# A change to a kernel

A Trainium2 kernel in Tile. Each change is traced through the code before it is run; then its result is given, and at the end why.

## The inputs

From the reference program:

~~~python
D_MODEL = 1024
BATCH = 1
SEQ = 512
DEPTH = 2
HEAD_DIM = 128
N_MEM_TOK = 256
MEM_HEADS = 4
MEM_W = MEM_HEADS * HEAD_DIM
A_GROUPS = ((128, 1), (512, 4), (2048, 16))
N_A_GROUPS = len(A_GROUPS)
A_HEADS = 8
A_W = A_HEADS * HEAD_DIM
B_Q_HEADS = 8
B_KV_HEADS = 2
B_GROUP = B_Q_HEADS // B_KV_HEADS
B_W = B_Q_HEADS * HEAD_DIM
B_KV_W = B_KV_HEADS * HEAD_DIM
MIX_W = A_W
BRANCH_W = MIX_W + MEM_W
IN_A = 3 * N_A_GROUPS * A_W + MEM_W + BRANCH_W
IN_B = B_W + 2 * B_KV_W + MEM_W + BRANCH_W
ROPE_THETA = 500000.0
ROT_DIM_A = HEAD_DIM // 4
AXIAL_THETA = 10000.0
GRID_W = 64
Q_BLOCK = 128
EPS = 1e-6
N_A = (DEPTH + 1) // 2
N_B = DEPTH // 2
kernel_name = 'hybrid_dilated_axial_gqa_encoder'
_drawn_inputs = setup_inputs
def setup_inputs(seed: int = 0) -> dict:
    key = jax.random.key(seed)
    ks = jax.random.split(key, 16)
    nrm = jax.random.normal
    f32 = jnp.float32
    return {
        'x': nrm(ks[0], (BATCH, SEQ, D_MODEL), f32),
        'mem': nrm(ks[1], (BATCH, N_MEM_TOK, D_MODEL), f32),
        'norm_g': 1.0 + 0.01 * nrm(ks[2], (DEPTH, D_MODEL), f32),
        'mem_norm_g': 1.0 + 0.01 * nrm(ks[3], (DEPTH, D_MODEL), f32),
        'w_mem_kv': nrm(ks[4], (DEPTH, D_MODEL, 2 * MEM_W), f32) * D_MODEL ** -0.5,
        'mem_qn_g': 1.0 + 0.01 * nrm(ks[5], (DEPTH, HEAD_DIM), f32),
        'mem_kn_g': 1.0 + 0.01 * nrm(ks[6], (DEPTH, HEAD_DIM), f32),
        'w_out': nrm(ks[7], (DEPTH, BRANCH_W, D_MODEL), f32) * BRANCH_W ** -0.5,
        'w_in_a': nrm(ks[8], (N_A, D_MODEL, IN_A), f32) * D_MODEL ** -0.5,
        'qn_a': 1.0 + 0.01 * nrm(ks[9], (N_A, N_A_GROUPS, HEAD_DIM), f32),
        'kn_a': 1.0 + 0.01 * nrm(ks[10], (N_A, N_A_GROUPS, HEAD_DIM), f32),
        'w_in_b': nrm(ks[11], (N_B, D_MODEL, IN_B), f32) * D_MODEL ** -0.5,
        'qn_b': 1.0 + 0.01 * nrm(ks[12], (N_B, HEAD_DIM), f32),
        'kn_b': 1.0 + 0.01 * nrm(ks[13], (N_B, HEAD_DIM), f32),
    }
def setup_inputs(seed=0):
    import zlib
    import numpy as np
    out = dict(_drawn_inputs(seed))
    spreads = {}
    factors = {'norm_g': 8.0,
     'mem_norm_g': 8.0,
     'mem_qn_g': 8.0,
     'mem_kn_g': 8.0,
     'qn_a': 8.0,
     'kn_a': 8.0,
     'qn_b': 8.0,
     'kn_b': 8.0}
    for name, (base, spread) in spreads.items():
        noise = np.random.default_rng([zlib.crc32(name.encode()), seed]).standard_normal(out[name].shape)
        drawn = base * np.exp(spread * noise) if base else spread * noise
        out[name] = __import__('jax').numpy.asarray(drawn.astype(out[name].dtype))
    for name, factor in factors.items():
        out[name] = (out[name] * factor).astype(out[name].dtype)
    return out
~~~

## The kernel

This version passes the check below. Parts that the changes do not touch are left out, as marked.

~~~python
import math
from contextlib import ExitStack
import numpy as np
import concourse.bass as bass
import concourse.tile as tile
from concourse import mybir
from concourse._compat import with_exitstack
F32 = mybir.dt.float32
F32R = mybir.dt.float32r
AF = mybir.ActivationFunctionType
ALU = mybir.AluOpType
AX = mybir.AxisListType
PSUM = bass.MemoryType.PSUM
DRAM = bass.MemoryType.DRAM
D, S, NM = 1024, 512, 256
EPS = 1e-6
QS = 128 ** -0.5
TCKW = {}
NBIG, NM4, NS2, SCRATCH = 7, 22, 14, 2048
RING, LEAD = 4, 2
BULK, ACTIVE = 2, 2
Y = [3, 2, 2, 2, 3, 2, 2, 1, 1, 1]
PLAN = ["T2"] * 2 + ["W1"] + ["W2"] * 9 + ["W1"] * 3 + ["O"] * 2 + ["T2"] * 2 + ["T4"] * 7 + ["O"] * 2
KEEP = {"T2": 6, "T4": 3, "O": 4, "W1": 8, "W2": 10}
class Driver:
    def __init__(self):
        self.slot = 0
        self.urgent = []
        self.bulk = []
        self.after = []
    def spawn(self, gen, delay=0):
        self.urgent.append([self.slot + delay, gen])
    def later(self, gen, delay=0):
        self.bulk.append([self.slot + delay, gen])
    def late(self, f):
        self.after.append(f)
    def _step(self, q, t):
        try:
            t[0] = self.slot + max(1, next(t[1]))
        except StopIteration:
            q.remove(t)
    def tick(self, bulk=None):
        self.slot += 1
        for t in list(self.urgent):
            if t[0] <= self.slot:
                self._step(self.urgent, t)
        n = bulk or BULK
        for t in self.bulk[:ACTIVE]:
            if n and t[0] <= self.slot:
                self._step(self.bulk, t)
                n -= 1
        for f in self.after:
            f()
        self.after = []
    def drain(self):
        while self.urgent or self.bulk:
            self.tick(ACTIVE)
@with_exitstack
def trunk_kernel(ctx: ExitStack, tc: tile.TileContext, x, mem, wall, norm_g, mem_norm_g, gcol,
                 qn_a, kn_a, qn_b, kn_b, ident_d, mask_d, tab_a, tab_b, out):
    nc = tc.nc
    V, A, G, T = nc.vector, nc.scalar, nc.gpsimd, nc.tensor
    pool = ctx.enter_context(tc.tile_pool(name="pool", bufs=1))
    small = ctx.enter_context(tc.tile_pool(name="small", bufs=6))
    psum = ctx.enter_context(tc.tile_pool(name="psum", bufs=4, space=PSUM))
    dram = ctx.enter_context(tc.tile_pool(name="dram", bufs=4, space=DRAM))
    ctx.enter_context(tc.manual_schedule())
    drv = Driver()
    def big(dt=F32, name="big"):
        return pool.tile([128, 2048], dt, tag="big", name=name, bufs=NBIG)
    def m4(dt=F32, name="m4"):
        return pool.tile([128, 1024], dt, tag="m4", name=name, bufs=NM4)
    def s2(dt=F32, name="s2"):
        return pool.tile([128, 512], dt, tag="s2", name=name, bufs=NS2)
    def pj(name="pj"):
        return psum.tile([128, 512], F32, tag="pj", name=name, bufs=4)
    def at(name="at"):
        return psum.tile([128, 512], F32, tag="at", name=name, bufs=4)
    def sm(n, name):
        return small.tile([128, n], F32, tag="sm%d" % n, name=name)
    def split(hi, lo, src, act=True):
        if act:
            A.copy(hi, src)
        else:
            V.tensor_copy(hi, src)
        V.tensor_tensor(lo, src, hi.bitcast(F32), ALU.subtract)
    def mm3(o, lh, ll, rh, rl, start, stop):
        T.matmul(o, lh, rh, start=start, stop=False, skip_group_check=True)
        T.matmul(o, lh, rl, start=False, stop=False, skip_group_check=True)
        T.matmul(o, ll, rh, start=False, stop=stop, skip_group_check=True)
    ORDER = ("21", "11", "T1", "T2", "22", "T3", "T4")
    SUMS = {"T1": ("12", "11", None), "T2": ("22", "T1", "T1"), "T3": ("22", "12", "12"), "T4": ("21", "T2", "21")}
    GROUPS = {"T2": (2, 2), "T4": (2, 4), "O": (3, 4)}
    class Weights:
        def __init__(self):
            self.items, self.last, self.need, self.allocs, self.sums = [], [], [], [], []
            d = g = 0
            for c, kind in enumerate(PLAN):
                base = len(self.items)
                if kind in GROUPS:
                    units, nb = GROUPS[kind]
                    for u in range(units):
                        for x in (2 * u, 2 * u + 1):
                            self.items.append((c, "P", x))
                            self.last.append(g + (u + 1) * nb - 1)
                            self.allocs.append(((c, "P", x), d, kind))
                            d += 1
                        self.need += [base + 2 * u + 2] * nb
                    g += units * nb
                else:
                    n = 1 if kind == "W1" else 2
                    for i, k in enumerate(ORDER):
                        for x in range(n):
                            self.items.append((c, k, x))
                            self.last.append(g)
                            self.need.append(len(self.items))
                            g += 1
                    a = []
                    for k in ("21", "11", "12", "22"):
                        for x in range(n):
                            a.append(((c, k, x), d, kind))
                            d += 1
                    if n == 2:
                        a.insert(6, ((c, "T1", 0), None, kind))
                        a.insert(8, ((c, "T1", 1), None, kind))
                    else:
                        a += [((c, k, 0), None, kind) for k in ("T1", "T2")]
                    self.allocs += a
                    for k in ("T1", "T2", "T3", "T4"):
                        for x in range(n):
                            s, t, o = SUMS[k]
                            o = None if n == 1 and k == "T2" else o
                            self.sums.append(((c, k, x), (c, s, x), (c, t, x), o and (c, o, x)))
            assert d == wall.shape[0], (d, wall.shape)
            self.g = -1
            self.live = 0
            self.tile, self.left, self.at = {}, {}, {}
            self.n_hi = self.n_lo = self.taken = 0
            self.op, self.hi_at, self.lo_done = [], [], set()
            self.is_item = set(self.items)
            self.users = {}
            for k in self.items:
                self.users[k] = self.users.get(k, 0) + 1
            for _, s, t, o in self.sums:
                self.users[s] = self.users.get(s, 0) + 1
                self.users[t] = self.users.get(t, 0) + 1
            self.root = {}
            for k, _, _, o in self.sums:
                if o:
                    r = self.root.get(o, o)
                    self.root[k] = r
                    self.users[r] += self.users[k]
        def use(self, key):
            r = self.root.get(key, key)
            self.users[r] -= 1
            if not self.users[r]:
                self.live -= 1
        def alloc(self):
            key, d, kind = self.allocs.pop(0)
            self.live += 1
            self.tile[key] = m4(name="wl")
            self.at[key] = self.g
            return key, d
        def dma(self):
            while self.allocs and self.allocs[0][1] is not None and self.live < KEEP[self.allocs[0][2]]:
                key, d = self.alloc()
                nc.sync.dma_start(self.tile[key], wall[d])
        def ripe(self, key, force):
            return key in self.tile and (force or self.g - self.at[key] >= (LEAD if key[1][0] != "T" else 1))
        def sum(self, force=False, want=None):
            for n, (key, s, t, o) in enumerate(self.sums[:12]):
                if want and key != want:
                    continue
                if not (self.ripe(s, force) and self.ripe(t, force)):
                    continue
                if o is None and (self.allocs[0][0] != key or self.live >= KEEP[self.allocs[0][2]]):
                    continue
                if o in self.is_item and o not in self.lo_done:
                    continue
                if key[1] == "T3" and (key[0], "T1", key[2]) not in self.at:
                    continue
                if o is None:
                    self.alloc()
                else:
                    self.tile[key] = self.tile[o]
                    self.at[key] = self.g
                G.tensor_tensor(self.tile[key], self.tile[s], self.tile[t], ALU.subtract)
                self.use(s)
                self.use(t)
                self.sums.pop(n)
                return True
            return False
        def hi(self, force=False):
            i = self.n_hi
            if i >= len(self.items) or not self.ripe(self.items[i], force):
                return False
            if i >= RING and self.last[i - RING] > self.g:
                return False
            self.n_hi += 1
            wh = pool.tile([128, 1024], F32R, tag="wh", name="wh", bufs=RING)
            wo = pool.tile([128, 1024], F32R, tag="wo", name="wo", bufs=RING)
# ... lines 202 to 205 left out
        def lo(self):
# ... lines 207 to 211 left out
            self.use(self.items[i])
        def ready(self, n):
            while self.n_lo < n:
                if self.n_hi == self.n_lo:
                    key = self.items[self.n_hi]
                    if key not in self.tile:
                        self.dma()
                    if key not in self.tile:
                        assert self.sum(True, key), (self.g, key)
                    assert self.hi(True), (self.g, key)
                self.lo()
# ... lines 223 to 231 left out
        def take(self):
            assert self.n_lo > self.taken, (self.g, self.taken)
            self.taken += 1
            return self.op[self.taken - 1]
    W = Weights()
    def chunk(units, nb, group, evac):
        ps = [None] * nb
        for u in range(units):
            w = []
            for h, l in (W.take(), W.take()):
                w += [(h[:, k * 512:(k + 1) * 512], l[:, k * 512:(k + 1) * 512]) for k in range(2)]
            for b in range(nb):
                if u == 0:
                    ps[b] = pj()
                group(w, u, b, ps[b])
                W.advance()
                if u == units - 1:
                    drv.spawn(evac(b, ps[b]), 2)
                drv.tick()
    PRODUCTS = (("12", 0, True), ("11", 1, True), ("S1", 0, True), ("S2", 1, False), ("S4", 0, False), ("S3", 1, False), ("22", 0, True))
    def s_chunk(n, act, ev, tokens=True):
        units, per = n // 256, 1024 // n
        bank, snap = [None, None], {}
        def keep(name, u, b):
            t = snap[name, u] = s2(name="sn")
            A.copy(t, b)
            yield 1
            if name == "s3":
                c = snap["s5", u]
                G.tensor_tensor(c, t, c, ALU.add)
                yield 2
                yield from ev("22", u, c)
        def add(q, name, u, b):
            t = snap[name, u]
            V.tensor_tensor(t, b, t, ALU.add)
            yield 1
            yield from ev(q, u, t)
        after = ((keep, "z"), (add, "11", "z"), (keep, "s5"), (keep, "s2"), (add, "12", "s2"), (keep, "s3"), (add, "21", "s3"))
        for i, (a, s, fresh) in enumerate(PRODUCTS):
            while a not in act:
                drv.tick()
            if fresh:
                bank[s] = [pj() for _ in range(units)]
            for x in range(units):
                wh, wo = [t.rearrange("p (k c) -> p k c", c=n) for t in W.take()]
                ah, al = act[a][:, 0], act[a][:, 1]
                for b in range(2):
                    o = bank[s][b] if units == 2 else bank[s][0][:, b * 256:(b + 1) * 256]
                    bs = slice(b * 128, (b + 1) * 128)
                    for k in range(per):
                        kk = x * per + k
                        st, sp = fresh and kk == 0 and (units == 2 or b == 0), kk == 3
                        if tokens:
                            mm3(o, ah[:, kk, bs], al[:, kk, bs], wh[:, k], wo[:, k], st, sp)
                        else:
                            mm3(o, wh[:, k, bs], wo[:, k, bs], ah[:, kk], al[:, kk], st, sp)
                W.advance()
                if x == units - 1:
                    f, *arg = after[i]
                    for u in range(units):
                        d = 2 if f is keep else 2 + u + (units == 1 and i == 6)
                        drv.spawn(f(*arg, u, bank[s][u]), d)
                drv.tick()
    def rstd_of(ss, n):
        r = sm(n, "rstd")
        e = sm(n, "mse")
        G.tensor_scalar(e, ss, EPS, None, ALU.add)
        G.tensor_tensor(r, e, half[:, 0:n], ALU.pow)
        return r
    ident = pool.tile([128, 128], F32, name="ident")
    mask = pool.tile([128, 512], F32, name="mask")
    gc = pool.tile([128, 10], F32, name="gc")
    gk = pool.tile([128, 3], F32, name="gk")
    ropeA = pool.tile([128, 2, 4, 6, 32], F32, name="ropeA")
    half = pool.tile([128, 8], F32, name="half")
    V.memset(half, -0.5)
    class Act:
        def __init__(self, n):
            per = 2048 // n
            self.tiles = [[big(F32R, "act").rearrange("p (k t) -> p k t", k=per) for _ in range(8 // per)] for _ in range(2)]
            self.part = [[t[:, k] for t in ts for k in range(per)] for ts in self.tiles]
            self.per = per
        def block(self, part, j, cs):
            return self.tiles[part][4 * j // self.per][:, 4 * j % self.per:4 * j % self.per + 4, cs]
    def norm_1(xb):
        ss = sm(2, "ss")
        for j in range(2):
            A.activation(at("sq"), xb[j], AF.Square, scale=1.0 / 32.0, accum_out=ss[:, j:j + 1])
        r, e = sm(1, "rstd"), sm(1, "mse")
        G.tensor_tensor(e, ss[:, 0:1], ss[:, 1:2], ALU.add)
        return rstd_of(e, 1)
    def norm_2(xb, r, row):
        for j in range(2):
            V.scalar_tensor_tensor(xb[j], xb[j], r, row[:, j * 512:(j + 1) * 512], ALU.mult, ALU.mult)
    def turn4(src, hi, lo):
        p = at("xT")
        for k in range(4):
            T.transpose(p[:, k * 128:(k + 1) * 128], src[:, k * 128:(k + 1) * 128], ident)
        split(hi, lo, p.rearrange("p (k t) -> p k t", k=4))
    def norm_3(xb, dst, c0, j):
        cs = slice(c0, c0 + 128)
        turn4(xb[j], dst.block(0, j, cs), dst.block(1, j, cs))
    def nat(b):
        return lambda act, p, k: act.part[p][k][:, b * 128:(b + 1) * 128]
    NAT = [nat(b) for b in range(4)]
    def proj_t(act, sels, evac):
        def group(w, u, b, p):
            for k in range(4):
                kk = 4 * u + k
                mm3(p, sels[b](act, 0, kk), sels[b](act, 1, kk), w[k][0], w[k][1], kk == 0, kk == 7)
        chunk(2, len(sels), group, evac)
    def proj_e(act, evac):
        def group(w, u, b, p):
            cs = slice(b * 128, (b + 1) * 128)
            for k in range(4):
                kk = 4 * u + k
                mm3(p, w[k][0][:, cs], w[k][1][:, cs], act.part[0][kk], act.part[1][kk], kk == 0, kk == 7)
        chunk(2, 4, group, evac)
    def head_sq(p, n=4):
        ss = sm(n, "hss")
        for j in range(n):
            jk = small.tile([128, 128], F32, tag="junk", name="junk", bufs=2)
            A.activation(jk, p[:, j * 128:(j + 1) * 128], AF.Square, scale=QS, accum_out=ss[:, j:j + 1])
        return rstd_of(ss, n)
    def head_mul(p, r, n=4, dst=None):
        xn = (s2(name="xn") if dst is None else dst).rearrange("p (a b) -> p a b", a=4)
        V.tensor_tensor(xn[:, 0:n], p.rearrange("p (a b) -> p a b", a=4)[:, 0:n],
                        r[:, 0:n, None].to_broadcast([128, n, 128]), ALU.mult)
        return xn
    def transpose4(xn, n=4):
        p = at("qT")
        for j in range(n):
            T.transpose(p[:, j * 128:(j + 1) * 128], xn[:, j, :], ident)
        return p.rearrange("p (a b) -> p a b", a=4)
    gq_m = [gc[:, 6 + i:7 + i] for i in range(2)]
    gk_m = [gc[:, 8 + i:9 + i] for i in range(2)]
    def halves(t):
        return [t[:, 0:512], t[:, 512:1024]]
    def mem_load(t):
        for b in range(2):
            nc.sync.dma_start(t[b], mem[b * 128:(b + 1) * 128])
    def mem_norm(M, row, layer):
        nc.sync.dma_start(row, mem_norm_g[layer:layer + 1, :].to_broadcast([128, D]))
        t = [m4(name="m") for _ in range(2)]
        mem_load(t)
        t = [halves(v) for v in t]
        yield 3
        n = [norm_1(t[b]) for b in range(2)]
        yield 1
        for b in range(2):
            norm_2(t[b], n[b], row)
        yield 1
        for b in range(2):
            for j in range(2):
                norm_3(t[b], M, b * 128, j)
            yield 1
    def put_norm(q, gain, hi, lo):
        drv.late(lambda: A.activation(hi, q, AF.Copy, scale=gain))
        yield 1
        V.scalar_tensor_tensor(lo, q, gain, hi.bitcast(F32), ALU.mult, ALU.subtract)
    def mem_kv(layer, M):
        kt_ = [m4(F32R, "kmT").rearrange("p (h t) -> p h t", h=4) for _ in range(2)]
        vt_ = [m4(F32R, "vm").rearrange("p (b e) -> p b e", b=2) for _ in range(2)]
        def ev_k(b, p):
            r = head_sq(p)
            yield 1
            xn = head_mul(p, r)
            yield 1
            q = transpose4(xn)
            cs = slice(b * 128, (b + 1) * 128)
            yield from put_norm(q, gk_m[layer], kt_[0][:, :, cs], kt_[1][:, :, cs])
        def ev_v(b, p):
            A.copy(vt_[0][:, b], p)
            yield 1
            V.tensor_tensor(vt_[1][:, b], p, vt_[0][:, b].bitcast(F32), ALU.subtract)
        proj_t(M, NAT[:2], ev_k)
        proj_t(M, NAT[:2], ev_v)
        return kt_, vt_
    def pipeline(n, *stages):
        last = max(k for k, _, _ in stages)
        for t in range(n + last):
            for k, f, late in stages:
                if 0 <= t - k < n:
                    if late:
                        drv.late(lambda f=f, i=t - k: f(i))
                    else:
                        f(t - k)
            yield 1
    def mem_attn(qm, km, vm, put):
        sc, pr, pts, tp, oo = {}, {}, {}, {}, {}
        def score(i):
            h, b2 = divmod(i, 2)
            sp = sc[i] = at("sm").rearrange("p (b k) -> p b k", b=2)
            for j in range(2):
                cs = slice((2 * b2 + j) * 128, (2 * b2 + j + 1) * 128)
                mm3(sp[:, j, :], qm[h // 2][0][:, h % 2, cs], qm[h // 2][1][:, h % 2, cs], km[0][:, h, :], km[1][:, h, :], True, True)
        def top(i):
            pr[i] = (sm(2, "nmm"), sm(2, "denm"), s2(name="pm").rearrange("p (b k) -> p b k", b=2))
            V.tensor_reduce(pr[i][0], sc[i], axis=AX.X, op=ALU.max, negate=True)
        def exps(i):
            nm, den, pp = pr[i]
            sp = sc.pop(i)
            for j in range(2):
                A.activation(pp[:, j], sp[:, j], AF.Exp, bias=nm[:, j:j + 1], accum_out=den[:, j:j + 1])
        def scale(i):
            _, den, pp = pr[i]
            rd = sm(2, "rdm")
            V.reciprocal(rd, den)
            for j in range(2):
                V.tensor_scalar(pp[:, j], pp[:, j], rd[:, j:j + 1], None, ALU.mult)
        def turn(i):
            pp = pr.pop(i)[2]
            pt2 = m4(F32R, "pmT").rearrange("p (a k q) -> p a k q", a=2, k=2)
            pts[i] = [pt2[:, 0], pt2[:, 1]]
            pt = tp[i] = at("pmt").rearrange("p (k q) -> p k q", k=2)
            for k in range(2):
                for j in range(2):
                    T.transpose(pt[:, k, j * 128:(j + 1) * 128], pp[:, j, k * 128:(k + 1) * 128], ident)
        def hi(i):
            A.copy(pts[i][0], tp[i])
        def lo(i):
            V.tensor_tensor(pts[i][1], tp.pop(i), pts[i][0].bitcast(F32), ALU.subtract)
        def pv(i):
            h, b2 = divmod(i, 2)
            p = pts.pop(i)
            if b2 == 0:
                oo[h] = at("om")
            for k in range(2):
                hs = slice(h * 128, (h + 1) * 128)
                mm3(oo[h][:, b2 * 256:b2 * 256 + 256], vm[0][:, k, hs], vm[1][:, k, hs], p[0][:, k], p[1][:, k],
                    k == 0, k == 1)
        def out_(i):
            h, b2 = divmod(i, 2)
            if b2:
                os = put(h)
                A.copy(os, oo.pop(h))
                put(h, os)
        yield from pipeline(8, (0, score, 0), (4, pv, 0), (3, turn, 0), (2, scale, 0), (1, exps, 0),
                            (0, top, 1), (3, hi, 1), (3, lo, 1), (4, out_, 1))
    def gate_chunk(os, first, ys, at_):
        yt = []
        for _ in range(4):
            t = m4(F32R, "y")
            yt.append((t[:, 0:512], t[:, 512:1024]))
        def ev(b, p):
            t = s2(name="th")
            A.activation(t, p, AF.Tanh, scale=0.5)
            yield 1
            V.scalar_tensor_tensor(t, t, 1.0, p, ALU.add, ALU.mult)
            while len(os) < first + 4:
                yield 1
            V.scalar_tensor_tensor(t, t, 0.5, os[first + b], ALU.mult, ALU.mult)
            yield 1
            A.copy(yt[b][0], t)
            yield 1
            V.tensor_tensor(yt[b][1], t, yt[b][0].bitcast(F32), ALU.subtract)
            ys[at_ + b] = yt[b]
        proj_e(H, ev)
    def out_proj(ys, evac):
        for n in range(2):
            def group(w, u, b, p):
                cs = slice(b * 128, (b + 1) * 128)
                while any(ys[4 * u + k] is None for k in range(4)):
                    drv.tick()
                for k in range(4):
                    kk = 4 * u + k
                    mm3(p, ys[kk][0][:, cs], ys[kk][1][:, cs], w[k][0], w[k][1], kk == 0, kk == 11)
            chunk(3, 4, group, lambda b, p, n=n: evac(n, b, p))
    xv = x.rearrange("(p c) d -> c p d", c=4)
    rows = [m4(name="nrow") for _ in range(2)]
    nc.scalar.dma_start(ident, ident_d)
    M = Act(NM)
    drv.spawn(mem_norm(M, rows[1], 0))
    drv.tick()
    W.dma()
    nc.scalar.dma_start(rows[0], norm_g[0:1, :].to_broadcast([128, D]))
    xt = [m4(name="x") for _ in range(4)]
    for c in range(4):
        nc.sync.dma_start(xt[c], xv[c])
    tabA = s2(name="tabA")[:, 0:256].rearrange("p (b c d) -> p b c d", b=2, c=4)
    grA = s2(name="grA")[:, 0:192].rearrange("p (s c) -> p s c", s=6)
    nc.sync.dma_start(gc, gcol)
    nc.sync.dma_start(mask, mask_d)
    nc.sync.dma_start(tabA, tab_a.rearrange("p (b c d) -> p b c d", b=2, c=4))
    nc.sync.dma_start(grA[:, 0:3], qn_a[0:1, :, 0:32].to_broadcast([128, 3, 32]))
    nc.sync.dma_start(grA[:, 3:6], kn_a[0:1, :, 0:32].to_broadcast([128, 3, 32]))
    H = {}
    def prep():
        xb = [halves(t) for t in xt]
        made = {}
        def put(k, c, src):
            if k not in made:
                made[k] = big(F32R, "h" + k).rearrange("p (a k t) -> p a k t", a=2, k=4)
            cs = slice(c * 128, (c + 1) * 128)
            turn4(src, made[k][:, 0, :, cs], made[k][:, 1, :, cs])
            if c:
                H[k] = made[k]
        r = norm_1(xb[0])
        yield 1
        norm_2(xb[0], r, rows[0])
        r = norm_1(xb[1])
        yield 1
        put("12", 0, xb[0][1])
        norm_2(xb[1], r, rows[0])
        r = norm_1(xb[2])
        yield 1
        put("11", 0, xb[0][0])
        put("12", 1, xb[1][1])
        norm_2(xb[2], r, rows[0])
        r = norm_1(xb[3])
        yield 1
        put("11", 1, xb[1][0])
        norm_2(xb[3], r, rows[0])
        sums = []
        for c in range(2):
            (a11, a12), (a21, a22) = xb[c], xb[c + 2]
            s1, s2_, s4 = s2(name="xs1"), s2(name="xs2"), s2(name="xs4")
            V.tensor_tensor(s1, a21, a22, ALU.add)
            V.tensor_tensor(s2_, s1, a11, ALU.subtract)
            G.tensor_tensor(a21, a11, a21, ALU.subtract)
            G.tensor_tensor(s4, a12, s2_, ALU.subtract)
            sums.append((s1, s2_, a21, s4, a22))
            yield 1
        for k, i in (("S1", 0), ("S2", 1), ("S4", 3), ("S3", 2), ("22", 4)):
            for c in range(2):
                put(k, c, sums[c][i])
            yield 1
    def setup():
        V.tensor_tensor(gk, gc[:, 0:3], gc[:, 3:6], ALU.mult)
        V.tensor_scalar(gk, gk, QS, None, ALU.mult)
        V.tensor_scalar(gc[:, 6:8], gc[:, 6:8], QS, None, ALU.mult)
        V.memset(gk[0:32, :], 1.0)
        V.tensor_scalar(grA[:, 0:3], grA[:, 0:3], QS, None, ALU.mult)
        yield 1
        for cs_ in range(2):
            G.tensor_tensor(ropeA[:, cs_], tabA[:, cs_, :, None, :].to_broadcast([128, 4, 6, 32]),
                            grA[:, None].to_broadcast([128, 4, 6, 32]), ALU.mult)
            yield 1
    for _ in range(6):
        drv.tick()
    W.ready(2)
    drv.spawn(prep(), 1)
    drv.spawn(setup(), 5)
    km, vm = mem_kv(0, M)
    od = dram.tile([12, 128, S], F32, name="od", bufs=1)
    o_done = set()
    def put_od(i, t=None):
        if t is None:
            return s2(name="o")
        nc.sync.dma_start(od[i], t)
        o_done.add(i)
    qm = [[m4(F32R, "qm").rearrange("p (h t) -> p h t", h=2) for _ in range(2)] for _ in range(2)]
    seen = [0]
    def ev_qm(q, u, t):
        i, j = int(q[0]) - 1, int(q[1]) - 1
        r = head_sq(t)
        yield 1
        head_mul(t, r, dst=t)
        yield 1
        p = at("qT")
        for n in range(4):
            T.transpose(p[:, n * 128:(n + 1) * 128], t[:, (n % 2 * 2 + n // 2) * 128:(n % 2 * 2 + n // 2 + 1) * 128], ident)
        p = p.rearrange("p (h t) -> p h t", h=2)
        hi, lo = [v[:, :, i * 256:(i + 1) * 256] for v in qm[j]]
        yield from put_norm(p, gq_m[0], hi, lo)
        seen[0] += 1
    s_chunk(256, H, ev_qm)
    def mem_a():
        while seen[0] < 4:
            yield 1
        yield from mem_attn(qm, km, vm, lambda h, t=None: put_od(8 + h, t))
    drv.later(mem_a())
    v0d = dram.tile([S, D], F32, name="v0d", bufs=1)
    v0w = v0d.rearrange("(p c) d -> c p d", c=4)
    def ev_v0(q, u, t):
        i, j = int(q[0]) - 1, int(q[1]) - 1
        nc.sync.dma_start(v0w[2 * i + u][:, j * 512:(j + 1) * 512], t)
        yield 1
    s_chunk(512, H, ev_v0)
    def head_chunk(h):
        qk0 = m4(name="qk0").rearrange("p (a t) -> p a t", a=2)
        qs = m4(name="qs").rearrange("p (a t) -> p a t", a=2)
        ks = m4(name="ks").rearrange("p (a t) -> p a t", a=2)
        v12 = m4(name="v12").rearrange("p (b a e) -> p b a e", b=4, a=2)
        n_done = [0]
        def ev(q, u, t):
            i, j = int(q[0]) - 1, int(q[1]) - 1
            b = 2 * i + u
            n, s0 = (2, 4) if j else (4, 0)
            r = head_sq(t, n)
            if j:
                A.copy(v12[:, b], t[:, 256:512].rearrange("p (a e) -> p a e", a=2))
            yield Y[0]
            xn = head_mul(t, r, n, dst=t)
            ta = small.tile([128, 4, 32], F32, tag="ta", name="ta", bufs=2)
            tb_ = small.tile([128, 4, 32], F32, tag="tb", name="tb", bufs=2)
            G.tensor_tensor(ta[:, 0:n], xn[:, 0:n, 0:32], ropeA[:, 0, b, s0:s0 + n], ALU.mult)
            G.tensor_tensor(tb_[:, 0:n], xn[:, 0:n, 0:32], ropeA[:, 1, b, s0:s0 + n], ALU.mult)
            yield Y[1]
            V.tensor_tensor(xn[:, 0:n, 0:16], ta[:, 0:n, 0:16], tb_[:, 0:n, 16:32], ALU.subtract)
            V.tensor_tensor(xn[:, 0:n, 16:32], ta[:, 0:n, 16:32], tb_[:, 0:n, 0:16], ALU.add)
            yield Y[2]
            p = transpose4(xn, n)
            cs = slice(b * 128, (b + 1) * 128)
            def put():
                if j:
                    A.activation(ks[:, 0, cs], p[:, 0], AF.Copy, scale=gk[:, 1:2])
                    V.tensor_scalar(ks[:, 1, cs], p[:, 1], gk[:, 2:3], None, ALU.mult)
                else:
                    A.copy(qs[:, :, cs], p[:, 1:3])
                    A.copy(qk0[:, 0].rearrange("p (a c) -> p c a", c=4)[:, b], p[:, 0])
                    V.tensor_scalar(qk0[:, 1].rearrange("p (a c) -> p c a", c=4)[:, b], p[:, 3], gk[:, 0:1], None, ALU.mult)
                n_done[0] += 1
            drv.late(put)
        s_chunk(512, H, ev)
        return qk0, qs, ks, v12, n_done
    MB = 3.0e38
    def attn_a(h, qk0, qs, ks, v12, n_done):
        while n_done[0] < 8:
            yield 1
        st = small.tile([128, 2, 2, 4], F32, tag="st", name="st", bufs=2)
        prob = [m4(name="p").rearrange("p (b k) -> p b k", b=4) for _ in range(2)]
        todo = []
        def exps():
            for o, b, c0, c1 in todo:
                A.activation(prob[o][:, b, c0:c1], prob[o][:, b, c0:c1], AF.Exp, bias=st[:, o, 0, b:b + 1],
                             scale=-1.0, accum_out=st[:, o, 1, b:b + 1])
            todo.clear()
# ... lines 660 to 685 left out
                def top(mine=mine, sp=sp):
                    for i, (o, b, c0, c1) in enumerate(mine):
                        V.tensor_tensor_reduce(prob[o][:, b, c0:c1], sp[:, i, c0:c1], mask[:, o * 256 + c0:o * 256 + c1],
                                               -1.0, MB, ALU.add, ALU.min, st[:, o, 0, b:b + 1])
# ... lines 690 to 697 left out
        ds = dram.tile([S, 2, 2], F32, name="ds")
        nat_v = ds.rearrange("(b p) o s -> p b o s", b=4)
        str_v = ds.rearrange("(p b) o s -> p b o s", b=4)
        stp = small.tile([128, 2, 4, 2], F32, tag="stp", name="stp", bufs=2)
        oth = small.tile([128, 2, 4, 2], F32, tag="oth", name="oth", bufs=2)
# ... lines 703 to 714 left out
        d = small.tile([128, 2, 8], F32, tag="d", name="d", bufs=2)
        V.tensor_tensor(d[:, 0], nm, own[:, :, 0], ALU.subtract)
        V.tensor_tensor(d[:, 1], nm, oth_[:, :, 0], ALU.subtract)
        e = small.tile([128, 2, 8], F32, tag="e", name="e", bufs=2)
        A.activation(e, d, AF.Exp)
        yield Y[5]
        w = small.tile([128, 2, 8], F32, tag="w", name="w", bufs=2)
# ... lines 722 to 727 left out
        c = small.tile([128, 2, 4], F32, tag="c", name="c", bufs=2)
# ... lines 729 to 732 left out
        def scale(o):
            for b in range(4):
                c0, c1 = (64 if o == 0 and b == 0 else 0), (192 if o == 0 and b == 3 else 256)
                V.tensor_scalar(prob[o][:, b, c0:c1], prob[o][:, b, c0:c1], c[:, o, b:b + 1], None, ALU.mult)
# ... lines 737 to 750 left out
            def comb():
                if o:
                    A.copy(rs, oo)
                else:
                    V.tensor_tensor(rs.rearrange("p (b a) -> p b a", b=4), oo.rearrange("p (a b) -> p b a", b=4),
                                    rs.rearrange("p (b a) -> p b a", b=4), ALU.add)
# ... lines 757 to 769 left out
    for h in range(8):
        drv.later(attn_a(h, *head_chunk(h)))
    ys = [None] * 12
    def gate_a(first, at_):
        yt = [[m4(F32R, "y").rearrange("p (h t) -> p h t", h=2) for _ in range(2)] for _ in range(2)]
        n_done = [0]
        def ev(q, u, t):
            i, j = int(q[0]) - 1, int(q[1]) - 1
            h0, ts = first + 2 * j, slice(i * 256, (i + 1) * 256)
            while not {h0, h0 + 1} <= o_done:
                yield 1
            o = s2(name="og")
            nc.sync.dma_start(o.rearrange("p (h t) -> p h t", h=2), od[h0:h0 + 2, :, ts].rearrange("h p t -> p h t"))
            th = s2(name="th")
            A.activation(th, t, AF.Tanh, scale=0.5)
            yield 1
            V.scalar_tensor_tensor(t, th, 1.0, t, ALU.add, ALU.mult)
            yield 1
            V.scalar_tensor_tensor(t, t, 0.5, o, ALU.mult, ALU.mult)
            yield 1
            tv = t.rearrange("p (h t) -> p h t", h=2)
            A.copy(yt[j][0][:, :, ts], tv)
            yield 1
            V.tensor_tensor(yt[j][1][:, :, ts], tv, yt[j][0][:, :, ts].bitcast(F32), ALU.subtract)
            n_done[0] += 1
            if n_done[0] == 4:
                for k in range(4):
                    ys[at_ + k] = (yt[k // 2][0][:, k % 2], yt[k // 2][1][:, k % 2])
        s_chunk(256, H, ev, tokens=False)
    gate_a(8, 0)
    gate_a(0, 4)
    gate_a(4, 8)
    x1d = dram.tile([S, D], F32, name="x1d", bufs=1)
    x1 = [None] * 4
    rows = big(name="nrow").rearrange("p (b d) -> p b d", b=2)
    nc.sync.dma_start(rows[:, 0], norm_g[1:2, :].to_broadcast([128, D]))
    xr = {}
    def load_x(src):
        def ld(i):
            n, b = divmod(i, 4)
            xr[i] = s2(name="xr")
            nc.sync.dma_start(xr[i], src[b][:, n * 512:(n + 1) * 512])
        return ld
    ldx = load_x(xv)
    def ev_o(n, b, p):
        i = 4 * n + b
        if i == 0:
            ldx(0)
            ldx(1)
            yield 1
        if i + 2 < 8:
            ldx(i + 2)
        if n == 0:
            x1[b] = halves(m4(name="x1"))
        V.tensor_tensor(x1[b][n], p, xr[i], ALU.add)
        yield 1
        nc.sync.dma_start(x1d[b * 128:(b + 1) * 128, n * 512:(n + 1) * 512], x1[b][n])
        if n:
            r = norm_1(x1[b])
            yield 1
            norm_2(x1[b], r, rows[:, 0])
            yield 1
            for j in range(2):
                norm_3(x1[b], H2, b * 128, j)
    M = Act(NM)
    drv.spawn(mem_norm(M, rows[:, 1], 1), 8)
    H2 = Act(S)
    out_proj(ys, ev_o)
    H = H2
    km, vm = mem_kv(1, M)
    qm = [[m4(F32R, "qm").rearrange("p (h t) -> p h t", h=2) for _ in range(2)] for _ in range(2)]
    def ev_qb(b, p):
        r = head_sq(p)
        yield 1
        xn = head_mul(p, r)
        yield 1
        q = transpose4(xn)
        cs = slice(b * 128, (b + 1) * 128)
        for j in range(2):
            drv.late(lambda j=j: A.activation(qm[j][0][:, :, cs], q[:, 2 * j:2 * j + 2], AF.Copy, scale=gq_m[1]))
        yield 1
        for j in range(2):
            V.scalar_tensor_tensor(qm[j][1][:, :, cs], q[:, 2 * j:2 * j + 2], gq_m[1], qm[j][0][:, :, cs].bitcast(F32),
                                   ALU.mult, ALU.subtract)
# ... lines 854 to 856 left out
    def put_pair(name, res):
        def put(h, t=None):
            if t is not None:
                res.append(t)
            elif h % 2 == 0:
                pairs[name] = m4(name=name)
                return pairs[name][:, 0:512]
            else:
                return pairs[name][:, 512:1024]
        return put
    drv.later(mem_attn(qm, km, vm, put_pair("om", om)), 3)
    ropeB = [m4(name="ropeB").rearrange("p (c b e) -> p c b e", c=2, b=4) for _ in range(2)]
    tb_raw = s2(name="tbraw").rearrange("p (c b e) -> p c b e", c=2, b=4)
    nc.sync.dma_start(tb_raw, tab_b.rearrange("p (c b e) -> p c b e", c=2, b=4))
    grB = s2(name="grB")[:, 0:256].rearrange("p (a e) -> p a e", a=2)
    nc.sync.dma_start(grB[:, 0], qn_b.to_broadcast([128, 128]))
    nc.sync.dma_start(grB[:, 1], kn_b.to_broadcast([128, 128]))
    def setup_b():
        V.tensor_scalar(grB[:, 0], grB[:, 0], QS, None, ALU.mult)
# ... lines 876 to 892 left out
    vb = [m4(F32R, "vb").rearrange("p (b e) -> p b e", b=4) for _ in range(2)]
    def late_split(hi, lo, src):
        drv.late(lambda: A.copy(hi, src))
        yield 1
        V.tensor_tensor(lo, src, hi.bitcast(F32), ALU.subtract)
# ... lines 898 to 912 left out
        def score(i):
            h, b = divmod(i, 4)
            qh, ql = qs_b[h // 4]
            cs = slice(b * 128, (b + 1) * 128)
            sc[i] = at("sb")
            mm3(sc[i], qh[h % 4 // 2][:, h % 2, cs], ql[h % 4 // 2][:, h % 2, cs], kbT[0][:, h // 4], kbT[1][:, h // 4], True, True)
        def top(i):
            pr[i] = sm(1, "nmb"), sm(1, "denb"), s2(name="pb")
            V.tensor_reduce(pr[i][0], sc[i], axis=AX.X, op=ALU.max, negate=True)
        def exps(i):
            nm, den, pp = pr[i]
            A.activation(pp, sc.pop(i), AF.Exp, bias=nm, accum_out=den)
        def scale(i):
            _, den, pp = pr[i]
            rd = sm(1, "rdb")
            V.reciprocal(rd, den)
            V.tensor_scalar(pp, pp, rd, None, ALU.mult)
# ... lines 930 to 937 left out
        def hi(i):
            b2, j = divmod(i, 2)
            A.copy(pts[b2][0][:, :, j * 128:(j + 1) * 128], tp[i])
        def lo(i):
            b2, j = divmod(i, 2)
            qs = slice(j * 128, (j + 1) * 128)
            V.tensor_tensor(pts[b2][1][:, :, qs], tp.pop(i), pts[b2][0][:, :, qs].bitcast(F32), ALU.subtract)
# ... lines 945 to 997 left out
    out_proj(ys, ev_o2)
    drv.drain()
def _pieces(w):
    k = w.shape[0]
    return w.reshape(k // 256, 2, 128, 512).transpose(0, 2, 1, 3).reshape(k // 256, 128, 1024)
def _quarters(w):
    n = w.shape[1] // 2
    return [w[r * 512:(r + 1) * 512, c * n:(c + 1) * n].reshape(n // 256, 1024 // n, 128, n).transpose(0, 2, 1, 3).reshape(-1, 128, 1024)
            for r, c in ((1, 0), (0, 0), (0, 1), (1, 1))]
def _weights(w_in_a, w_in_b, w_mem_kv, w_out):
    wa, wb = w_in_a[0], w_in_b[0]
    out = []
    def cols(w, *starts, n=512):
        out.append(_pieces(np.concatenate([w[:, s:s + n] for s in starts], axis=1)))
    def w_o(w):
        for c in range(2):
            p = w[:, c * 512:(c + 1) * 512]
            out.append(_pieces(np.concatenate([p[1024:], p[:1024]], axis=0)))
    cols(w_mem_kv[0], 0)
    cols(w_mem_kv[0], 512)
    out += _quarters(wa[:, 9216:9728])
    out += _quarters(wa[:, 6144:7168])
    for h in range(8):
        out += _quarters(np.concatenate([wa[:, s * 1024 + h * 128:s * 1024 + (h + 1) * 128] for s in (0, 1, 2, 3, 4, 5, 7, 8)], axis=1))
    for s in (9728 + 1024, 9728, 9728 + 512):
        out += _quarters(wa[:, s:s + 512])
    w_o(w_out[0])
    cols(w_mem_kv[1], 0)
    cols(w_mem_kv[1], 512)
    cols(wb, 1536)
    cols(wb, 1024)
# ... lines 1029 to 1034 left out
def _constants():
    def inv(dim, theta):
        e = -np.arange(0, dim, 2, dtype=np.float32) / np.float32(dim)
        return (np.float64(theta) ** e.astype(np.float64)).astype(np.float32)
# ... lines 1039 to 1041 left out
    a = ang[tok].astype(np.float64)
    tab_a = np.stack([np.cos(a), np.sin(a)], axis=1)
    tab_a = np.concatenate([tab_a, tab_a], axis=-1).astype(np.float32).reshape(128, 256)
    iv = inv(64, 10000.0)
    angb = np.concatenate([(pos // 64).astype(np.float32)[:, None] * iv, (pos % 64).astype(np.float32)[:, None] * iv], axis=1)
# ... lines 1047 to 1052 left out
    ok_s = np.concatenate([np.abs(p - k) <= 64, (p - k) % 4 == 0], axis=1)
    mask = np.where(np.concatenate([ok_l, ok_s], axis=1), 0.0, -1e30).astype(np.float32)
    return np.eye(128, dtype=np.float32), mask, tab_a, tab_b
def _arrays(inputs):
    f = {k: np.asarray(v) for k, v in inputs.items()}
    ident, mask, tab_a, tab_b = _constants()
    gcol = np.stack([f["qn_a"][0, 0], f["qn_a"][0, 1], f["qn_a"][0, 2], f["kn_a"][0, 0], f["kn_a"][0, 1], f["kn_a"][0, 2],
                     f["mem_qn_g"][0], f["mem_qn_g"][1], f["mem_kn_g"][0], f["mem_kn_g"][1]], axis=1)
# ... lines 1061 to 1067 left out
def kernel(**inputs):
# ... lines 1069 to 1072 left out
    for name, a in _arrays(inputs).items():
        a = np.ascontiguousarray(a)
        arrays[f"in_{name}_dram"] = a
        args.append(nc.dram_tensor(f"in_{name}_dram", a.shape, mybir.dt.from_np(a.dtype), kind="ExternalInput").ap())
    args.append(nc.dram_tensor("out_0_dram", (S, D), F32, kind="ExternalOutput").ap())
# ... lines 1078 to 1082 left out
~~~

## The check

Each version is built for the chip and then run in the instruction-level simulator with its race detector on. The run must end, and the outputs must be finite and agree with the reference within bounds. A version can fail by a data race, a semaphore race, a deadlock, NaN or inf, wrong values, a read of memory that it has not written, or a refusal by the build. The simulator fills memory that was never written with NaN and refuses most reads of bytes that still belong to an earlier tile. Tile gives a tile its slot at its first write; tiles of one tag take their slots in the order in which the code first writes them, while other ready work may be reordered; a deadlock over slots is found when the kernel is built.

## Change 1, to the kernel above

~~~diff
--- before.py
+++ after.py
@@ -18,10 +18,10 @@
 TCKW = {}
 NBIG, NM4, NS2, SCRATCH = 7, 22, 14, 2048
 RING, LEAD = 4, 2
-BULK, ACTIVE = 2, 2
+BULK, ACTIVE, MEM_AT = 2, 2, 5
 Y = [3, 2, 2, 2, 3, 2, 2, 1, 1, 1]
-PLAN = ["T2"] * 2 + ["W1"] + ["W2"] * 9 + ["W1"] * 3 + ["O"] * 2 + ["T2"] * 2 + ["T4"] * 7 + ["O"] * 2
-KEEP = {"T2": 6, "T4": 3, "O": 4, "W1": 8, "W2": 10}
+PLAN = ["W2"] + ["T2"] * 2 + ["W1", "W2s"] + ["W2"] * 7 + ["W1"] * 3 + ["O"] * 2 + ["T2b"] * 2 + ["T4"] * 7 + ["O"] * 2
+KEEP = {"T2": 6, "T2b": 4, "T4": 3, "O": 4, "W1": 8, "W2": 9, "W2s": 8}
 class Driver:
     def __init__(self):
         self.slot = 0
@@ -90,7 +90,7 @@
         T.matmul(o, ll, rh, start=False, stop=stop, skip_group_check=True)
     ORDER = ("21", "11", "T1", "T2", "22", "T3", "T4")
     SUMS = {"T1": ("12", "11", None), "T2": ("22", "T1", "T1"), "T3": ("22", "12", "12"), "T4": ("21", "T2", "21")}
-    GROUPS = {"T2": (2, 2), "T4": (2, 4), "O": (3, 4)}
+    GROUPS = {"T2": (2, 2), "T2b": (2, 2), "T4": (2, 4), "O": (3, 4)}
     class Weights:
         def __init__(self):
             self.items, self.last, self.need, self.allocs, self.sums = [], [], [], [], []
@@ -161,8 +161,9 @@
             self.tile[key] = m4(name="wl")
             self.at[key] = self.g
             return key, d
-        def dma(self):
-            while self.allocs and self.allocs[0][1] is not None and self.live < KEEP[self.allocs[0][2]]:
+        def dma(self, most=9):
+            while self.allocs and self.allocs[0][1] is not None and self.live < KEEP[self.allocs[0][2]] and most:
+                most -= 1
                 key, d = self.alloc()
                 nc.sync.dma_start(self.tile[key], wall[d])
         def ripe(self, key, force):
@@ -304,11 +305,14 @@
     gk = pool.tile([128, 3], F32, name="gk")
     ropeA = pool.tile([128, 2, 4, 6, 32], F32, name="ropeA")
     half = pool.tile([128, 8], F32, name="half")
+    ones = pool.tile([1, 128], F32, name="ones")
     V.memset(half, -0.5)
+    V.memset(ones, 1.0)
+    A.activation(small.tile([128, 1], F32, tag="sm1", name="warm"), half[:, 0:1], AF.Exp)
     class Act:
-        def __init__(self, n):
-            per = 2048 // n
-            self.tiles = [[big(F32R, "act").rearrange("p (k t) -> p k t", k=per) for _ in range(8 // per)] for _ in range(2)]
+        def __init__(self, n, small_=False):
+            per = (1024 if small_ else 2048) // n
+            self.tiles = [[(m4 if small_ else big)(F32R, "act").rearrange("p (k t) -> p k t", k=per) for _ in range(8 // per)] for _ in range(2)]
             self.part = [[t[:, k] for t in ts for k in range(per)] for ts in self.tiles]
             self.per = per
         def block(self, part, j, cs):
@@ -367,24 +371,37 @@
     gk_m = [gc[:, 8 + i:9 + i] for i in range(2)]
     def halves(t):
         return [t[:, 0:512], t[:, 512:1024]]
-    def mem_load(t):
+    def row_load(name, src):
+        rows[name] = [s2(name="row") for _ in range(2)]
+        for j in range(2):
+            nc.scalar.dma_start(rows[name][j][0:1, :], src[:, j * 512:(j + 1) * 512])
+    def row_spread(name):
+        r = m4(name="row")
+        for j in range(2):
+            p = at("row")
+            T.matmul(p, ones, rows[name][j][0:1, :], start=True, stop=True)
+            A.copy(r[:, j * 512:(j + 1) * 512], p)
+        rows[name] = r
+    Ms = {}
+    def mem_norm(layer):
+        row_load("m", mem_norm_g[layer:layer + 1, :])
+        t = [m4(name="m") for _ in range(2)] if layer == 0 else big(name="m").rearrange("p (b d) -> b p d", b=2)
         for b in range(2):
             nc.sync.dma_start(t[b], mem[b * 128:(b + 1) * 128])
-    def mem_norm(M, row, layer):
-        nc.sync.dma_start(row, mem_norm_g[layer:layer + 1, :].to_broadcast([128, D]))
-        t = [m4(name="m") for _ in range(2)]
-        mem_load(t)
         t = [halves(v) for v in t]
         yield 3
+        row_spread("m")
         n = [norm_1(t[b]) for b in range(2)]
         yield 1
         for b in range(2):
-            norm_2(t[b], n[b], row)
-        yield 1
+            norm_2(t[b], n[b], rows["m"])
+        yield 1
+        M = Act(NM, True) if layer == 0 else Act(NM)
         for b in range(2):
             for j in range(2):
                 norm_3(t[b], M, b * 128, j)
             yield 1
+        Ms[layer] = M
     def put_norm(q, gain, hi, lo):
         drv.late(lambda: A.activation(hi, q, AF.Copy, scale=gain))
         yield 1
@@ -498,23 +515,25 @@
                     mm3(p, ys[kk][0][:, cs], ys[kk][1][:, cs], w[k][0], w[k][1], kk == 0, kk == 11)
             chunk(3, 4, group, lambda b, p, n=n: evac(n, b, p))
     xv = x.rearrange("(p c) d -> c p d", c=4)
-    rows = [m4(name="nrow") for _ in range(2)]
+    xt = [m4(name="x") for _ in range(4)]
+    rows = {}
+    nc.sync.dma_start(xt[0], xv[0])
     nc.scalar.dma_start(ident, ident_d)
-    M = Act(NM)
-    drv.spawn(mem_norm(M, rows[1], 0))
-    drv.tick()
-    W.dma()
-    nc.scalar.dma_start(rows[0], norm_g[0:1, :].to_broadcast([128, D]))
-    xt = [m4(name="x") for _ in range(4)]
-    for c in range(4):
-        nc.sync.dma_start(xt[c], xv[c])
+    row_load("x0", norm_g[0:1, :])
+    W.dma(1)
+    nc.sync.dma_start(xt[1], xv[1])
+    W.dma(3)
+    nc.sync.dma_start(xt[2], xv[2])
+    W.dma(1)
+    nc.sync.dma_start(xt[3], xv[3])
+    W.dma(2)
     tabA = s2(name="tabA")[:, 0:256].rearrange("p (b c d) -> p b c d", b=2, c=4)
     grA = s2(name="grA")[:, 0:192].rearrange("p (s c) -> p s c", s=6)
-    nc.sync.dma_start(gc, gcol)
-    nc.sync.dma_start(mask, mask_d)
-    nc.sync.dma_start(tabA, tab_a.rearrange("p (b c d) -> p b c d", b=2, c=4))
-    nc.sync.dma_start(grA[:, 0:3], qn_a[0:1, :, 0:32].to_broadcast([128, 3, 32]))
-    nc.sync.dma_start(grA[:, 3:6], kn_a[0:1, :, 0:32].to_broadcast([128, 3, 32]))
+    nc.scalar.dma_start(gc, gcol)
+    nc.scalar.dma_start(mask, mask_d)
+    nc.scalar.dma_start(tabA, tab_a.rearrange("p (b c d) -> p b c d", b=2, c=4))
+    nc.scalar.dma_start(grA[:, 0:3], qn_a[0:1, :, 0:32].to_broadcast([128, 3, 32]))
+    nc.scalar.dma_start(grA[:, 3:6], kn_a[0:1, :, 0:32].to_broadcast([128, 3, 32]))
     H = {}
     def prep():
         xb = [halves(t) for t in xt]
@@ -527,21 +546,22 @@
             if c:
                 H[k] = made[k]
         r = norm_1(xb[0])
-        yield 1
-        norm_2(xb[0], r, rows[0])
+        row_spread("x0")
+        norm_2(xb[0], r, rows["x0"])
+        put("12", 0, xb[0][1])
         r = norm_1(xb[1])
         yield 1
-        put("12", 0, xb[0][1])
-        norm_2(xb[1], r, rows[0])
+        W.ready(1)
+        norm_2(xb[1], r, rows["x0"])
+        put("12", 1, xb[1][1])
+        put("11", 0, xb[0][0])
         r = norm_1(xb[2])
         yield 1
-        put("11", 0, xb[0][0])
-        put("12", 1, xb[1][1])
-        norm_2(xb[2], r, rows[0])
+        put("11", 1, xb[1][0])
+        norm_2(xb[2], r, rows["x0"])
         r = norm_1(xb[3])
         yield 1
-        put("11", 1, xb[1][0])
-        norm_2(xb[3], r, rows[0])
+        norm_2(xb[3], r, rows["x0"])
         sums = []
         for c in range(2):
             (a11, a12), (a21, a22) = xb[c], xb[c + 2]
@@ -551,8 +571,9 @@
             G.tensor_tensor(a21, a11, a21, ALU.subtract)
             G.tensor_tensor(s4, a12, s2_, ALU.subtract)
             sums.append((s1, s2_, a21, s4, a22))
-            yield 1
-        for k, i in (("S1", 0), ("S2", 1), ("S4", 3), ("S3", 2), ("22", 4)):
+            put("S1", c, s1)
+        yield 1
+        for k, i in (("S2", 1), ("S4", 3), ("S3", 2), ("22", 4)):
             for c in range(2):
                 put(k, c, sums[c][i])
             yield 1
@@ -567,12 +588,20 @@
             G.tensor_tensor(ropeA[:, cs_], tabA[:, cs_, :, None, :].to_broadcast([128, 4, 6, 32]),
                             grA[:, None].to_broadcast([128, 4, 6, 32]), ALU.mult)
             yield 1
-    for _ in range(6):
+    drv.spawn(prep(), 1)
+    drv.spawn(setup(), 8)
+    while "12" not in H:
         drv.tick()
-    W.ready(2)
-    drv.spawn(prep(), 1)
-    drv.spawn(setup(), 5)
-    km, vm = mem_kv(0, M)
+    W.ready(1)
+    v0d = dram.tile([S, D], F32, name="v0d", bufs=1)
+    v0w = v0d.rearrange("(p c) d -> c p d", c=4)
+    def ev_v0(q, u, t):
+        i, j = int(q[0]) - 1, int(q[1]) - 1
+        nc.sync.dma_start(v0w[2 * i + u][:, j * 512:(j + 1) * 512], t)
+        yield 1
+    drv.spawn(mem_norm(0), MEM_AT)
+    s_chunk(512, H, ev_v0)
+    km, vm = mem_kv(0, Ms[0])
     od = dram.tile([12, 128, S], F32, name="od", bufs=1)
     o_done = set()
     def put_od(i, t=None):
@@ -601,13 +630,6 @@
             yield 1
         yield from mem_attn(qm, km, vm, lambda h, t=None: put_od(8 + h, t))
     drv.later(mem_a())
-    v0d = dram.tile([S, D], F32, name="v0d", bufs=1)
-    v0w = v0d.rearrange("(p c) d -> c p d", c=4)
-    def ev_v0(q, u, t):
-        i, j = int(q[0]) - 1, int(q[1]) - 1
-        nc.sync.dma_start(v0w[2 * i + u][:, j * 512:(j + 1) * 512], t)
-        yield 1
-    s_chunk(512, H, ev_v0)
     def head_chunk(h):
         qk0 = m4(name="qk0").rearrange("p (a t) -> p a t", a=2)
         qs = m4(name="qs").rearrange("p (a t) -> p a t", a=2)
@@ -801,8 +823,7 @@
     gate_a(4, 8)
     x1d = dram.tile([S, D], F32, name="x1d", bufs=1)
     x1 = [None] * 4
-    rows = big(name="nrow").rearrange("p (b d) -> p b d", b=2)
-    nc.sync.dma_start(rows[:, 0], norm_g[1:2, :].to_broadcast([128, D]))
+    row_load("x1", norm_g[1:2, :])
     xr = {}
     def load_x(src):
         def ld(i):
@@ -814,6 +835,7 @@
     def ev_o(n, b, p):
         i = 4 * n + b
         if i == 0:
+            row_spread("x1")
             ldx(0)
             ldx(1)
             yield 1
@@ -827,16 +849,15 @@
         if n:
             r = norm_1(x1[b])
             yield 1
-            norm_2(x1[b], r, rows[:, 0])
+            norm_2(x1[b], r, rows["x1"])
             yield 1
             for j in range(2):
                 norm_3(x1[b], H2, b * 128, j)
-    M = Act(NM)
-    drv.spawn(mem_norm(M, rows[:, 1], 1), 8)
+    drv.spawn(mem_norm(1), 4)
     H2 = Act(S)
     out_proj(ys, ev_o)
     H = H2
-    km, vm = mem_kv(1, M)
+    km, vm = mem_kv(1, Ms[1])
     qm = [[m4(F32R, "qm").rearrange("p (h t) -> p h t", h=2) for _ in range(2)] for _ in range(2)]
     def ev_qb(b, p):
         r = head_sq(p)
@@ -1013,10 +1034,10 @@
         for c in range(2):
             p = w[:, c * 512:(c + 1) * 512]
             out.append(_pieces(np.concatenate([p[1024:], p[:1024]], axis=0)))
+    out += _quarters(wa[:, 6144:7168])
     cols(w_mem_kv[0], 0)
     cols(w_mem_kv[0], 512)
     out += _quarters(wa[:, 9216:9728])
-    out += _quarters(wa[:, 6144:7168])
     for h in range(8):
         out += _quarters(np.concatenate([wa[:, s * 1024 + h * 128:s * 1024 + (h + 1) * 128] for s in (0, 1, 2, 3, 4, 5, 7, 8)], axis=1))
     for s in (9728 + 1024, 9728, 9728 + 512):
~~~

### Trace

1. Hunks in order.
 - Constants: `MEM_AT`; `PLAN` begins with `W2` and gains kinds `W2s`, `T2b`; `KEEP` W2 goes 10→9; `GROUPS` gains `T2b`.
 - `dma(most=9)`: a cap on weight loads.
 - `ones` [1,128], a `warm` activation into tag sm1, `Act(n, small_)` using tag m4.
 - `row_load`/`row_spread`: a gain row goes into s2 partition 0, then a K=1 matmul into `at`, then a copy into m4. `mem_norm` builds M itself and stores `Ms[layer]`; the layer 1 input sits in one big tile.
 - Prologue: DMA order and queues, `prep` regrouped, `setup` at delay 8, V0 chunk moved before `mem_kv`.
 - Layer 1: `rows` becomes a dict, `row_load("x1")`, `mem_norm(1)` at delay 4.
 - `_weights`: V0 quarters moved first.

2. Does the plan still match `wall`? Old: T2×2, W1, W2×9. New: W2, T2×2, W1, W2s, W2×7, so nine two-tile chunks again and d is unchanged. `_weights` now emits V0, mem K, mem V, mem Q, then eight heads. The code takes `s_chunk(512, H, ev_v0)`, `mem_kv`, `s_chunk(256, …)`, heads. `n = 1 if kind == "W1" else 2` gives W2s two tiles, and `kind in GROUPS` catches T2b. The orders agree.

3. Can the prologue weight loads run dry or trip an assertion? A W2 chunk allocates 21,21,11,11,12,12,T1,22,T1,22. Calls `dma(1)`, `dma(3)`, `dma(1)`, `dma(2)` issue 1+3+1+1=6, the last stopping at T1, whose d is None. `W.ready(1)` in `prep` needs item (0,"21",0), which is loaded. The second `W.ready(1)` does nothing. `need[0]` is 1 for W2, so the first `take` has its item. `advance` is left out; earlier W2 chunks relied on it for later items.

4. Does `KEEP` 9 or 8 starve T1? A forced T1_0 comes when all earlier items are split: live is 6, then 7, and 11_0 is freed, giving 6. 22_0 makes 7, T1_1 makes 8 and frees 11_1, 22_1 makes 8. Limit 8 admits each step since 7<8. Unforced, T1_0 before 11_0 is split leaves 7, then 22_0 makes 8 and T1_1 waits; 11_0 and 11_1 are split before item T1_1 is needed, so a slot returns. At the next kind T2 (limit 6), a forced P item comes after every T4 is split, when live is 0. The assertions hold.

5. Tick trace of the new start. Slot 1: `prep` norms block 0, `row_spread("x0")`, puts "12" half 0. Slot 2: `W.ready(1)`, "12" half 1, so `H["12"]` exists and the loop ends. `mem_norm(0)` is set for slot 7. Slot 3: "11" complete. Slot 4: norm of block 3, the sums and S1. Slots 5 to 8: S2, S4, S3, 22. The products ask for "11" after slot 4, S1 after 6, S2 after 8, later ones afterwards. Each exists when asked for.

6. Are the regrouped `prep` values right? `put("12", 0, xb[0][1])` follows `norm_2(xb[0])`; `put("11", 1, …)` follows `norm_2(xb[1])`. Sums start after all four norms. `put("S1", c, s1)` reads s1, and only `a21` is overwritten in place, after `s1` read it; Tile orders that. For c=1, `made["S1"]` exists, so H is set. Correct.

7. Is `Ms[0]` set before `mem_kv(0, Ms[0])`? Steps at slots 7, 10, 11, 12, 13, 14; the last sets `Ms`. The V0 chunk has 14 ticks from slot 2, ending at 16. The key exists. For layer 1, delay 4 plus seven slots is well inside out_proj's 24 ticks.

8. Is the row broadcast legal and initialised? `T.matmul(p, ones, rows[name][j][0:1, :])` has lhsT [1,128], rhs [1,512] and writes [128,512] fp32, one 2 KiB bank, with `start=True`. It reads only partition 0, which the DMA wrote; `V.memset(ones, 1.0)` wrote the other operand. One product by 1.0 per output keeps the row to fp32 matmul accuracy. `A.copy` writes both halves of `r` before `norm_2` reads it. `rows` is assigned `{}` before the first call. `warm` reads `half` after its memset and nobody reads it.

9. Do the big slots fit? Early there are seven H tiles, and M is four m4 tiles (per=4, two per part). `block` gives `tiles[part][j]` with k 0 to 3, matching. Layer 1: input 1, M 2, H2 4, total 7=NBIG, after the old H is released by matmuls already emitted. Closed.

10. m4, 22 slots. Start: x 4, x0 row 1, weights 9, mem input 2, m row 1, M 4 = 21, and x and its row are mostly gone by slot 12. `mem_kv`: W up to 8, M 4, km/vm 4, qm 4 = 20. Head 0: km/vm 4, qm 4, W 9, qk0, qs and v12 3, pmT about 2 = 22, which is exact. Entering head 1, qm and km have been read by `score` after eight pipeline steps, about tick 14, so vm 2, W 9, heads 8, pmT 2 = 21. Layer 1 out_proj: y 12, x1 4, x1 row 1, m row 1, W 4 = 22 under `T2b` 4. Tight, but within the count.

11. s2, 14 slots. Slot 5: tabA, grA 2, xs 6, z 2 = 10, x0 rows already spread. By slot 7 the xs tiles are consumed, so the m rows fit. At the last gate, pending evs hold a few snaps, og and th, plus the x1 rows, and j=0 evs finish ahead of j=1. The m rows go within a few slots. No overflow is shown; attention's own s2 use is partly left out.

12. Could a scalar-queue DMA that waits for a slot stall work that frees it? `row_load` at the start has free slots. For x1 and m(1), the holders' readers are mostly emitted already and the count above leaves room. No cycle is visible.

13. Does `setup` at slot 8 precede its readers? `gq_m` is read in `ev_qm` and `ropeA` in heads, both well after slot 16. `gk_m` is not scaled there. Order holds.

14. `big(name="m").rearrange("p (b d) -> b p d", b=2)`: `t[b]` is partition-first again with 1024 contiguous elements. `[halves(v) for v in t]` iterates the view itself; whether that ends cleanly at 2 depends on the builder and no printed line shows it. It is a residual risk, not a finding.

15. Weighing: no fault is established. The riskiest new accesses are the exactly full m4 pool at head 0 and out_proj, closed by `KEEP` W2 9 and T2b 4, and the iterated view. A slot deadlock would be the likeliest alternative. The forecast is a pass.

Verdict before the run: it passes the check (chance of passing: 77 in 100).

### Result

The version passed the check.

## Why change 1 passed

A near version deadlocked:

~~~text
DeadlockException: Deadlock detected!
Tile x1_7414 (needed by I-7415, InstTensorTensor from kernel.py::846) is waiting for a slot of tag 'm4' of pool 'pool' (bufs=22); all of that tag's slots are held by row_7340, wl_7140, wl_7319, wl_7334, wl_7336, wl_7338, wl_7409, x1_7365, x1_7369, x1_7390, y_5964, y_5965, y_5966, y_5967, y_6332, y_6333, y_6334, y_6335, y_6708, y_6709, y_6710, y_6711.
Tile wh_7459 (needed by I-7461, InstTensorCopy from kernel.py::203) is waiting for a slot of tag 'wh' (without tag= or offset=, a tile's tag is its name) of pool 'pool' (bufs=4); all of that tag's slots are held by wh_7229, wh_7316, wh_7383, wh_7406.
[cut]
~~~

From that version to this one:

~~~diff
--- before.py
+++ after.py
@@ -21,6 +21,6 @@
 BULK, ACTIVE, MEM_AT = 2, 2, 5
 Y = [3, 2, 2, 2, 3, 2, 2, 1, 1, 1]
-PLAN = ["W2"] + ["T2"] * 2 + ["W1", "W2s"] + ["W2"] * 7 + ["W1"] * 3 + ["O"] * 2 + ["T2"] * 2 + ["T4"] * 7 + ["O"] * 2
-KEEP = {"T2": 6, "T4": 3, "O": 4, "W1": 8, "W2": 9, "W2s": 8}
+PLAN = ["W2"] + ["T2"] * 2 + ["W1", "W2s"] + ["W2"] * 7 + ["W1"] * 3 + ["O"] * 2 + ["T2b"] * 2 + ["T4"] * 7 + ["O"] * 2
+KEEP = {"T2": 6, "T2b": 4, "T4": 3, "O": 4, "W1": 8, "W2": 9, "W2s": 8}
 class Driver:
     def __init__(self):
@@ -91,5 +91,5 @@
     ORDER = ("21", "11", "T1", "T2", "22", "T3", "T4")
     SUMS = {"T1": ("12", "11", None), "T2": ("22", "T1", "T1"), "T3": ("22", "12", "12"), "T4": ("21", "T2", "21")}
-    GROUPS = {"T2": (2, 2), "T4": (2, 4), "O": (3, 4)}
+    GROUPS = {"T2": (2, 2), "T2b": (2, 2), "T4": (2, 4), "O": (3, 4)}
     class Weights:
         def __init__(self):
~~~

The place that decides it is the `m4` pool (22 slots) during the first `out_proj`. Twelve `y` tiles stay until their matmuls are done, and four `x1` tiles and the `row_spread("x1")` copy join them. That leaves 22 − 12 − 4 − 1 = 5 slots for prefetched weights. `dma` stops at `KEEP` of the next kind: 4 for `O`, then 4 for `T2b`, so the emitted peak is 21.

The near version used `T2` there, with limit 6: 12 + 4 + 1 + 6 = 23. Its message lists 12 `y`, 6 `wl`, 3 `x1` and 1 `row`, exactly 22, while the fourth tile, `x1_7414`, waits. The second line shows `wh_7459` waiting on a full `wh` ring. Likely the next `lo` subtract, which would free a `wl` slot, is written behind the blocked `ev_o` add in VectorE's order under `manual_schedule`, and the later weights cannot be split until ring matmuls finish, which wait for the bank that this add must empty; the message is cut.

The differing lines only rename the layer 1 kind to `T2b`, give it limit 4 and register it in `GROUPS`. The earlier passing kernel kept limit 6, but its gain rows lay in a `big` tile: 12 + 4 + 6 = 22, once the two `m` input tiles, which its `mem_norm` also put in `m4`, were freed.

The rule comes from the code's counts and the message: tiles held together must not exceed the tag's slots.

On a chip. No chip run of this version is shown, and a pass in the simulator leaves that open.

The trace in hindsight. Step 10 decided it, by counting out_proj against `T2b` 4, and it named the real hazard. Its "m row 1" in that sum is false: `mem_norm(1)` spreads its row 7 slots after the spawn and last reads it at 8, while `ev_o` spreads the x1 row at 10 or later, so the peak is 12 + 4 + 1 + 4 = 21, not 22. Step 15's "exactly full" for out_proj fails with it. The near message likewise shows a single `row`.

The result settles step 14's doubt about iterating the rearranged view, and the doubts in steps 11 and 12. Step 11 rested partly on left-out attention lines, and step 3 leaned on the left-out `advance`.

To carry over. When a change moves a tile into a shared tag beside a prefetcher, add up that tag's long-held tiles and the prefetch limit in force at that phase, and compare the sum with the tag's slots.
